# A change to a kernel

A Trainium2 kernel in Tile for eight cores. Each change is traced through the code before it is run; then its result is given, and at the end why.

## The inputs

From the reference program:

~~~python
D_MODEL = 2048
BATCH = 1
SEQ = 256
DEPTH = 2
HEAD_DIM = 128
GRID_W = 64
BLOCK = 128
EPS = 1e-6
NEG_INF = -1e30
NA_HEADS = 8
NA_WIN_R = 8
NA_WIN_C = 16
GQ_HEADS = 8
GKV_HEADS = 2
ROPE_BASE = 10000.0
DIL_GROUPS = ((128, 1), (512, 4), (2048, 16))
DIL_HEADS_PER_GROUP = 4
DIL_HEADS = 12
ALIBI_MAX_EXP = 8.0
WA = NA_HEADS * HEAD_DIM
WB_Q = GQ_HEADS * HEAD_DIM
WB_KV = GKV_HEADS * HEAD_DIM
WC = DIL_HEADS * HEAD_DIM
WC_OUT = DIL_HEADS_PER_GROUP * HEAD_DIM
SPLIT_SIZES = (WA, WA, WA, WB_Q, WB_KV, WB_KV, WC, WC, WC, WA, WB_Q, WC_OUT, 3 * D_MODEL)
N_IN = WA * 4 + WB_Q * 2 + WB_KV * 2 + WC * 3 + WC_OUT + 3 * D_MODEL
kernel_name = "hybrid_gated_parallel_encoder"
_drawn_inputs = setup_float32
def setup_float32(seed: int = 0) -> dict:
    key = jax.random.key(0)
    ks = jax.random.split(key, 12)
    f32 = jnp.float32
    return {
        "x": jax.random.normal(ks[0], (BATCH, SEQ, D_MODEL), f32),
        "pre_norm_g": 1.0 + 0.02 * jax.random.normal(ks[1], (DEPTH, D_MODEL), f32),
        "w_in": jax.random.normal(ks[2], (DEPTH, D_MODEL, N_IN), f32) * D_MODEL ** -0.5,
        "b_gate": 0.1 * jax.random.normal(ks[3], (DEPTH, 3 * D_MODEL), f32),
        "q_norm_g": 1.0 + 0.02 * jax.random.normal(ks[4], (DEPTH, HEAD_DIM), f32),
        "k_norm_g": 1.0 + 0.02 * jax.random.normal(ks[5], (DEPTH, HEAD_DIM), f32),
        "rpb": 0.1 * jax.random.normal(ks[6], (DEPTH, NA_HEADS, 2 * NA_WIN_R - 1, 2 * NA_WIN_C - 1), f32),
        "w_branch_a": jax.random.normal(ks[7], (DEPTH, WA, D_MODEL), f32) * WA ** -0.5,
        "w_branch_b": jax.random.normal(ks[8], (DEPTH, WB_Q, D_MODEL), f32) * WB_Q ** -0.5,
        "w_branch_c": jax.random.normal(ks[9], (DEPTH, WC_OUT, D_MODEL), f32) * WC_OUT ** -0.5,
        "w_out": jax.random.normal(ks[10], (DEPTH, D_MODEL, D_MODEL), f32) * D_MODEL ** -0.5,
        "post_norm_g": 1.0 + 0.02 * jax.random.normal(ks[11], (DEPTH, D_MODEL), f32),
    }
def setup_float32(seed=0):
    import zlib
    import numpy as np
    out = dict(_drawn_inputs(seed))
    spreads = {}
    factors = {'q_norm_g': 8.0, 'k_norm_g': 8.0}
    for name, (base, spread) in spreads.items():
        noise = np.random.default_rng([zlib.crc32(name.encode()), seed]).standard_normal(out[name].shape)
        drawn = base * np.exp(spread * noise) if base else spread * noise
        out[name] = __import__('jax').numpy.asarray(drawn.astype(out[name].dtype))
    for name, factor in factors.items():
        out[name] = (out[name] * factor).astype(out[name].dtype)
    return out
def setup_inputs():
    return {k: jnp.asarray(v).astype(jnp.bfloat16) for k, v in setup_float32(0).items()}
~~~

## The kernel

This version passes the check below. Parts that the changes do not touch are left out, as marked.

~~~python
import contextlib
import ml_dtypes
import numpy as np
import concourse.bass as bass
from concourse import mybir
BF = mybir.dt.bfloat16
F32 = mybir.dt.float32
F16 = mybir.dt.float16
ALU = mybir.AluOpType
ACTF = mybir.ActivationFunctionType
AX = mybir.AxisListType
RG = [list(range(8))]
D = 2048
EPS = 1e-6
SCALE = 128.0 ** -0.5
NEG = -1e30
# ... lines 17 to 26 left out
def _consts():
    cb = np.zeros((128, 512), np.float32)
# ... lines 29 to 39 left out
    cb[:, 256:512] = np.tile(np.where(ok, 0.0, NEG), (2, 4))
    cf = np.zeros((128, 1024), np.float32)
# ... lines 42 to 66 left out
def kernel(tc, ins, outs):
# ... lines 68 to 73 left out
    cb_d = nc.inline_tensor(cbn, name="k_cb")
    cf_d = nc.inline_tensor(cfn, name="k_cf")
    dt_d = nc.inline_tensor(dtn, name="k_dt")
    sl_d = nc.inline_tensor(sln, name="k_sl")
    pid = nc.partition_id()
    half = pid % 2
    sp = pid // 2
# ... lines 81 to 90 left out
    with contextlib.ExitStack() as es:
# ... lines 92 to 95 left out
        cpool = es.enter_context(tc.sbuf_pool(name="cpool", bufs=1))
        wpool = es.enter_context(tc.sbuf_pool(name="wpool", bufs=1))
        ring = es.enter_context(tc.sbuf_pool(name="ring", bufs=3))
        apool = es.enter_context(tc.sbuf_pool(name="apool", bufs=1))
        tpool = es.enter_context(tc.sbuf_pool(name="tpool", bufs=1))
        fpool = es.enter_context(tc.sbuf_pool(name="fpool", bufs=5))
        pp = es.enter_context(tc.psum_pool(name="pp", bufs=3))
        pa = es.enter_context(tc.psum_pool(name="pa", bufs=5))
        def mmt():
            return pp.tile([128, 512], F32, name="mm")
        def att(dt=F32):
            return pa.tile([128, 512 if dt == F32 else 1024], dt, name="at")
# ... lines 108 to 111 left out
        def open_block(outs_, n):
            box["st"] = contextlib.ExitStack()
            box["cc"] = box["st"].enter_context(
                tc.collective(replica_groups=RG, shared_outs=[t[:] for t in outs_], sems=n)
            )
            box["i"] = 0
        def exchange(dst, src, a2a=False, gate=False):
            cc = box["cc"]
            sem = cc.sems[box["i"]]
            box["i"] += 1
            kw = {"rearrange": PAT_A2A} if a2a else {"repeat": PAT_AG if len(src.shape) == 2 else "R p a f -> S p R a f"}
            inc = cc.remote_dma_broadcast_einops(dst, src, remote_sem=sem, **kw)
            g = nc.gpsimd.memset(gtile[:, 0:1], 0.0) if gate else None
            cc.wait_inc(sem, inc, acquire=[dst])
            return g
        wv_in = [w_in[l].rearrange("(k p) n -> p k n", p=128) for l in range(2)]
        def load_c(l, qs, gate=None):
# ... lines 129 to 139 left out
        def load_col(l, name, col, gate=None):
# ... lines 141 to 143 left out
        def load_5(l, gate=None):
            return load_col(l, "w5", (pid % 4) * 128 + quad * 4608 + 4096, gate)
        def load_k(l):
            t = wpool.tile([128, 4, 128], BF, name="wk")
            nc.sync.dma_start(out=t[:], in_=wv_in[l][:, bass.ds((pid % 4) * 4, 4), bass.ds(quad * 128 + 4096, 128)])
            return t
        def load_a(l, qs, gate=None):
            r = []
            col = sp * 1024 + (pid // 6) * 6144 + half * 512
            for q in qs:
                t = wpool.tile([128, 4, 512], BF, name=f"wa{q}")
                after(nc.sync.dma_start(out=t[:], in_=wv_in[l][:, 4 * q : 4 * q + 4, bass.ds(col, 512)]), gate)
                r.append(t)
            return r
        def load_g(l, b, gate=None):
            t = ring.tile([128, 16, 256], BF, name="w")
            after(
                nc.sync.dma_start(out=t[:], in_=wv_in[l][:, :, bass.ds(pid * 256 + 11776 + b * D, 256)]), gate
            )
            return t
        def load_b(l, gate=None):
            wab = ring.tile([128, 16, 256], BF, name="w")
            wbc = wpool.tile([128, 4, 256], BF, name="wbc")
            r = []
            for b in range(3):
                t = wbc[:, :, :] if b == 2 else wab[:, 8 * b : 8 * b + 8, :]
                after(nc.sync.dma_start(out=t, in_=wbr[b][l].rearrange("(k p) n -> p k n", p=128)), gate)
                r.append(t)
            return r
        def load_o(l, gate=None):
            t = ring.tile([128, 16, 256], BF, name="w")
            after(nc.sync.dma_start(out=t[:], in_=w_out[l].rearrange("(k p) n -> p k n", p=128)), gate)
            return t
        xn = apool.tile([128, 2, D], BF, name="xn")
        xv = ins["x"][0].rearrange("(h p) d -> p h d", p=128)
        cb = cpool.tile([128, 512], BF, name="cb")
        cf = cpool.tile([128, 1024], F32, name="cf")
# ... lines 181 to 190 stand in the diff
        nc.gpsimd.dma_start(out=rowsB[18:20, :], in_=ins["k_norm_g"][:, :])
        bgv = ins["b_gate"].rearrange("l (b n) -> (l b) n", b=3)
        for kk in range(2):
            nc.gpsimd.dma_start(
                out=rowsB[4 + 6 * kk : 10 + 6 * kk, :], in_=bgv[:, bass.ds(pid * 256 + kk * 128, 128)]
            )
        Wc = load_c(0, range(4))
        W5 = load_5(0)
# ... lines 199 to 204 stand in the diff
        one1 = cpool.tile([128, 1], BF, name="one1")
        nc.vector.memset(one1[:], 1.0)
        mhalf = cpool.tile([128, 4], F32, name="mhalf")
        nc.vector.memset(mhalf[:], -0.5)
# ... lines 209 to 236 stand in the diff
        ]
        for h in range(2):
            for q in range(4):
                for kk in range(4):
                    k = 4 * q + kk
                    nc.tensor.transpose(
                        tps[q][:, kk, h * 128 : h * 128 + 128], xn[:, h, k * 128 : k * 128 + 128], ident
                    )
            if h == 0:
                colp = att(BF)
# ... lines 247 to 253 stand in the diff
        psr0_ = att()
        for h in range(2):
            dg = tpool.tile([128, 128], F32, name=f"diag{h}")
            nc.vector.tensor_scalar(out=dg[:], in0=identf, scalar1=rs0[:, h : h + 1], scalar2=None, op0=ALU.mult)
# ... lines 258 to 263 stand in the diff
        for k in range(16):
# ... lines 265 to 287 stand in the diff
            cp2 = att(BF)
            nc.tensor.transpose(cp2[:, 0:32], rowsB[:, :], ident[0:32, 0:32])
            nc.vector.tensor_copy(out=cols[:, 32:64], in_=cp2[:, 0:32])
            nc.vector.tensor_scalar(out=bgh[:], in0=cols[:, 36:48], scalar1=0.5, scalar2=None, op0=ALU.mult)
        def setup_bias():
            for l in range(2):
                pj = att()
                nc.tensor.matmul(
                    pj[:], lhsT=cb[:, 128:256], rhs=skew[:, l, :, :].rearrange("p a f -> p (a f)"), start=True, stop=True
                )
                for hh in range(2):
                    nc.vector.scalar_tensor_tensor(
                        out=biasA[:, l, hh * 256 : hh * 256 + 256],
                        in0=pj[:, hh * 256 : hh * 256 + 256],
                        scalar=1.0 / SCALE,
                        in1=cb[:, 256:512],
                        op0=ALU.mult,
                        op1=ALU.add,
                    )
        def silu2(z, dst, tag):
            n = dst.shape[-1]
            th = tpool.tile([128, 256], F32, name="th" + tag)
            nc.scalar.activation(th[:, 0:n], z, ACTF.Tanh, scale=0.5)
            nc.vector.scalar_tensor_tensor(out=dst, in0=th[:, 0:n], scalar=1.0, in1=z, op0=ALU.add, op1=ALU.mult)
        def vnat(vts, name):
            n = len(vts)
            v = tpool.tile([128, n * 2, 128], F16, name=name)
            pv = att(F16)
            for g, vt in enumerate(vts):
                for kb in range(2):
                    o = (g * 2 + kb) * 128
                    nc.tensor.transpose(pv[:, o : o + 128], vt[:, kb * 128 : kb * 128 + 128], identh[:])
            nc.scalar.copy(out=v[:].rearrange("p a f -> p (a f)"), in_=pv[:, 0 : n * 256])
            return v
        def soft(S, nh, nkeys, vfn, zs, dst, scale, tag):
# ... lines 323 to 334 left out
            for h in range(nh):
                nc.scalar.activation(
# ... lines 337 to 339 left out
                    bias=nm[:, h : h + 1],
                    scale=SCALE if scale is None else scale[:, h : h + 1],
                    accum_out=sm[:, h : h + 1],
# ... lines 343 to 371 left out
            while zs not in ready:
                yield
            nc.vector.scalar_tensor_tensor(
                out=dst, in0=py[:, 0:w], scalar=0.25, in1=ready[zs][:], op0=ALU.mult, op1=ALU.mult
            )
        def proj(ps, w, src, start=True, stop=True, f0=0, fn=256):
            for k in range(16):
                nc.tensor.matmul(
                    ps, lhsT=w[:, k, :], rhs=src[:, k, :], start=(start and k == 0), stop=(stop and k == 15)
                )
                if k % 8 == 7:
                    yield
        ready = {}
        x1v = x0T[:].bitcast(F16)
        st = None
        for l in range(2):
            ready.clear()
            recC = apool.tile([128, 8, 256], F16, name="recC")
            all5 = apool.tile([128, 8, 256], F16, name="all5")
            recA = apool.tile([128, 8, 256], F16, name="recA")
            yA = apool.tile([128, 8, 256], F16, name="yA")
            yB = apool.tile([128, 8, 256], F16, name="yB")
            yC = apool.tile([128, 8, 128], F16, name="yC")
            mall = [apool.tile([128, 8, 2, 128], F16, name=f"mall{h}") for h in range(2)]
            dsts = [recC, all5, recA, yA, yB, yC] + mall
# ... lines 397 to 409 stand in the diff
                    nc.tensor.matmul(
                        psc[s // 2][:, (s % 2) * 256 : (s % 2) * 256 + 256],
                        lhsT=Wc[k // 4][:, k % 4, s * 128 : s * 128 + 128],
                        rhs=hT[:, k, :],
                        start=(k == 0 and s % 2 == 0),
                        stop=(k == 15 and s % 2 == 1),
                    )
            sendC = apool.tile([128, 8, 256], F16, name="sendC")
# ... lines 418 to 424 stand in the diff
                    )
            gC = exchange(recC[:], sendC[:], a2a=True, gate=(l == 1))
            if l == 1:
                Wz = load_col(1, "wz", sp * 128 + 11264, gC)
            ps5 = mmt()
            for _ in proj(ps5[:, 0:256], W5, hT):
                pass
            send5 = apool.tile([128, 256], F16, name="send5")
            nc.scalar.copy(out=send5[:], in_=ps5[:, 0:256])
            g5 = exchange(all5[:], send5[:], gate=True)
# ... lines 435 to 447 stand in the diff
            def units():
                nonlocal Wg, Wc, Wb
                psa = [mmt(), mmt()]
                for k in range(16):
                    for s in range(4):
                        nc.tensor.matmul(
                            psa[s // 2][:, (s % 2) * 256 : (s % 2) * 256 + 256],
                            lhsT=Wa[k // 4][:, k % 4, s * 128 : s * 128 + 128],
                            rhs=hT[:, k, :],
# ... lines 457 to 459 left out
                    if k % 2 == 1 and k < 15:
                        yield
                for s in range(2):
                    eng = nc.vector.tensor_copy if s == 0 else nc.scalar.copy
                    eng(out=sendA[:, bass.ds(half * 4 + 2 * s, 2), :], in_=psa[s][:].rearrange("p (a f) -> p a f", a=2))
                gA = exchange(recA[:], sendA[:], a2a=True, gate=(l == 1))
                if l == 1:
                    Wg += [load_g(1, 1, gA), load_g(1, 2, gA)]
                yield
                if l == 0:
                    psk = att()
                    for part in range(2):
                        hsrc = (hT, hlo)[part]
                        for k in range(4):
                            nc.tensor.matmul(
                                psk[:, 0:256],
                                lhsT=Wk[:, k, :],
                                rhs=hsrc[:, bass.ds((pid % 4) * 4 + k, 1), :].rearrange("p o f -> p (o f)"),
# ... lines 478 to 495 left out
                psz = mmt()
                for k in range(16):
                    nc.tensor.matmul(
                        psz[:, 0:128],
                        lhsT=Wz[:, k, :],
                        rhs=hT[:, k, bass.ds(half * 128, 128)],
# ... lines 502 to 504 left out
                szc = tpool.tile([128, 128], F32, name="szc")
                silu2(psz[:, 0:128], szc[:], "c")
                ready["c"] = szc
                yield
                psb = mmt()
                yield from proj(psb[:, 0:256], Wzb, hT)
                szb = tpool.tile([128, 256], F32, name="szb")
                silu2(psb[:, 0:256], szb[:], "b")
                ready["b"] = szb
                for b in range(3):
                    ps = mmt()
                    for k in range(16):
                        for s in range(2):
                            nc.tensor.matmul(
                                ps[:, s * 256 : s * 256 + 256],
                                lhsT=Wg[b][:, k, s * 128 : s * 128 + 128],
                                rhs=hT[:, k, :],
                                start=(k == 0 and s == 0),
                                stop=(k == 15 and s == 1),
                            )
                        if k % 4 == 3 and k < 15:
                            yield
# ... lines 527 to 533 stand in the diff
                    yield
            def chain_b():
                while "q" not in ready:
                    yield
                qb32 = ready["q"]
                sq = fpool.tile([128, 512], F32, name="f2k")
                qn = fpool.tile([128, 512], F32, name="f2k")
                qr = fpool.tile([128, 2, 256], F32, name="f2k")
                rq = tpool.tile([128, 4], F32, name="rq")
                rsc = tpool.tile([128, 2], F32, name="rsc")
                for s in range(2):
                    if s == 1:
                        while box["round"] < kround:
                            yield
                        src = tpool.tile([128, 256], F32, name="kb32")
                        flat = lambda i: kall[:, bass.ds(quad * 4 + i, 1), :].rearrange("p o f -> p (o f)")
                        if l == 0:
                            nc.vector.tensor_tensor(out=src[:], in0=flat(0), in1=flat(1), op=ALU.add)
                            nc.vector.tensor_tensor(out=src[:], in0=src[:], in1=flat(2), op=ALU.add)
                            nc.vector.tensor_tensor(out=src[:], in0=src[:], in1=flat(3), op=ALU.add)
                        else:
                            nc.vector.tensor_copy(
                                out=src[:], in_=all5[:, bass.ds(quad, 1), :].rearrange("p o f -> p (o f)")
                            )
                    else:
                        src = qb32
                    sl_ = slice(s * 256, s * 256 + 256)
                    nc.scalar.activation(sq[:, sl_], src[:], ACTF.Square)
                    nc.vector.tensor_scalar(
                        out=qn[:, sl_],
                        in0=src[:],
                        scalar1=cols[:, 48 + 2 * s + l : 49 + 2 * s + l],
# ... lines 566 to 586 left out
                    else:
                        nc.vector.tensor_tensor(out=sq[:, sl_], in0=sq[:, sl_], in1=qn[:, sl_], op=ALU.add)
                        dgs = []
                        for h in range(2):
                            dg = tpool.tile([128, 128], F32, name=f"diag{h}")
# ... lines 592 to 612 left out
                def vf():
                    vbT = tpool.tile([128, 256], F16, name="vbT")
                    nc.vector.tensor_copy(
                        out=vbT[:], in_=all5[:, bass.ds(quad + 2, 1), :].rearrange("p o f -> p (o f)")
                    )
                    return vnat([vbT[:]], "vb")
                ysb = apool.tile([128, 256], F16, name="ysb")
                yield from soft(pS[:].rearrange("p (h f) -> p h f", h=2), 2, 256, vf, "b", ysb[:], rsc, "b")
                box["gB"] = exchange(yB[:], ysb[:], gate=True)
            def chain_c():
                pS0, pS1 = att(), att()
                SC = tpool.tile([128, 1, 768], F32, name="SC")
                for g in range(3):
                    o = pS0[:, g * 256 : g * 256 + 256] if g < 2 else pS1[:, 0:256]
                    nc.tensor.matmul(
                        o, lhsT=recC[:, g, bass.ds(half * 128, 128)], rhs=recC[:, 3 + g, :], start=True, stop=True
                    )
                    nc.vector.scalar_tensor_tensor(
                        out=SC[:, 0, g * 256 : g * 256 + 256],
                        in0=dtab[:, g * 256 : g * 256 + 256],
                        scalar=slp[:, g : g + 1],
                        in1=o,
                        op0=ALU.mult,
                        op1=ALU.add,
                    )
                yield
                def vf():
                    vcT = tpool.tile([128, 256], F16, name="vcT")
                    nc.vector.tensor_copy(
                        out=vcT[:], in_=all5[:, bass.ds(sp + 4, 1), :].rearrange("p o f -> p (o f)")
                    )
                    return vnat([recC[:, 6, :], recC[:, 7, :], vcT[:]], "vc")
                ysc = apool.tile([128, 128], F16, name="ysc")
# ... lines 646 to 651 stand in the diff
                    in_=recA[:].rearrange("p (t u) f -> p t u f", u=2)[:, :, bass.ds(quad, 1), :].rearrange(
                        "p t o f -> p t (o f)"
                    ),
                )
                sza = tpool.tile([128, 256], F32, name="sza")
                ready["a"] = sza
                yield
                pS = att()
                for h in range(2):
                    nc.tensor.matmul(
                        pS[:, h * 256 : h * 256 + 256],
                        lhsT=hA[:, 0, h * 128 : h * 128 + 128],
                        rhs=hA[:, 1, :],
# ... lines 665 to 667 left out
                SA = fpool.tile([128, 512], F32, name="f2k")
                nc.vector.tensor_tensor(out=SA[:], in0=pS[:], in1=biasA[:, l, :], op=ALU.add)
                silu2(hA[:, 3, :], sza[:], "a")
                yield
                ysa = apool.tile([128, 256], F16, name="ysa")
                yield from soft(
# ... lines 674 to 676 left out
                    lambda: vnat([hA[:, 2, :]], "va"),
# ... lines 678 to 681 left out
                )
                exchange(yA[:], ysa[:])
            tg = apool.tile([128, 3, 2, 256], F32, name="tg")
            Wb = None
            fill = units()
            for _ in range(4 if l else 9):
# ... lines 688 to 694 stand in the diff
            rnd = 0
            done = False
            while live or starts or not done:
                box["round"] = rnd
                if rnd in starts:
# ... lines 700 to 707 left out
            if l == 1:
                x1n = apool.tile([128, 2, D], F16, name="hT")
                for h in range(2):
                    for q in range(4):
                        tp = pp.tile([128, 512], F16, name="mm")
                        for kk in range(4):
                            k = 4 * q + kk
                            nc.tensor.transpose(
                                tp[:, kk * 128 : kk * 128 + 128], x1v[:, k, h * 128 : h * 128 + 128], identh[:]
                            )
                        (nc.scalar.copy if q % 2 else nc.vector.tensor_copy)(
                            out=x1n[:, h, q * 512 : q * 512 + 512], in_=tp[:]
# ... lines 720 to 766 stand in the diff
                usends, sqss = [], []
                def stats(h):
                    pst = att()
                    for s in range(3):
                        for blk in range(2):
                            nc.tensor.matmul(
                                pst[:, s : s + 1],
                                lhsT=sqss[h][:, s, blk * 128 : blk * 128 + 128],
                                rhs=one1[:],
# ... lines 776 to 784 stand in the diff
                    for k in range(16):
                        for s in range(2):
                            nc.tensor.matmul(
                                po[:, s * 128 : s * 128 + 128],
                                lhsT=Wo[:, k, s * 128 : s * 128 + 128],
                                rhs=mall[h][:, k // 2, k % 2, :],
                                start=(k == 0 and s == 0),
                                stop=(k == 15 and s == 1),
                            )
                    usend = apool.tile([128, 2, 128], F16, name=f"usend{h}")
                    for s in range(2):
# ... lines 796 to 804 stand in the diff
                    nc.scalar.activation(sqs[:, 0, :], po[:, 0:256], ACTF.Square)
                    nc.vector.tensor_tensor(
                        out=sqs[:, 1, :].rearrange("p (a f) -> p a f", a=2),
                        in0=usend[:],
                        in1=x0T[:, bass.ds(pid * 2, 2), hs],
# ... lines 810 to 867 stand in the diff
                    po = mmt()
                    for k in range(16):
                        nc.tensor.matmul(
                            po[:, 0:256],
                            lhsT=mall[h][:, k // 2, k % 2, :],
                            rhs=Wo[:, k, :],
                            start=(k == 0),
# ... lines 875 to 881 stand in the diff
                    exchange(fall[h][:], fsend[:])
                box["st"].close()
                ov = out[0].rearrange("(h p) d -> p h d", p=128)
                for h in range(2):
                    r3 = tpool.tile([128, 1], F32, name=f"a1{h}")
                    nc.vector.tensor_reduce(
                        out=r3[:], in_=fall[h][:, :, 128:129].rearrange("p r f -> p f r"), axis=AX.X, op=ALU.add
                    )
                    rstd_of(r3[:], r3[:])
# ... lines 891 to 904 stand in the diff
~~~

## The check

Each version is built for the chip and then run in the instruction-level simulator with its race detector on. The run must end, and the outputs must be finite and agree with the reference within bounds. A version can fail by a data race, a semaphore race, a deadlock, NaN or inf, wrong values, a read of memory that it has not written, or a refusal by the build. The simulator fills memory that was never written with NaN and refuses most reads of bytes that still belong to an earlier tile. Tile gives a tile its slot at its first write; tiles of one tag take their slots in the order in which the code first writes them, while other ready work may be reordered; a deadlock over slots is found when the kernel is built.

## Change 1, to the kernel above

~~~diff
--- before.py
+++ after.py
@@ -181,10 +181,10 @@
         rowsA = cpool.tile([32, 128], BF, name="rowsA")
         rowsB = cpool.tile([32, 128], BF, name="rowsB")
         nc.sync.dma_start(out=xn[:, 0, :], in_=xv[:, 0, :])
+        nc.sync.dma_start(out=cb[:], in_=cb_d[:, :])
+        nc.sync.dma_start(out=xn[:, 1, :], in_=xv[:, 1, :])
         nc.sync.dma_start(out=rowsA[:], in_=ins["pre_norm_g"].rearrange("l (k p) -> (l k) p", p=128))
-        nc.scalar.dma_start(out=cb[:], in_=cb_d[:, :])
-        nc.scalar.dma_start(out=xn[:, 1, :], in_=xv[:, 1, :])
-        nc.scalar.dma_start(out=cf[:, 0:512], in_=cf_d[:, 0:512])
+        nc.sync.dma_start(out=cf[:, 0:512], in_=cf_d[:, 0:512])
         nc.vector.memset(rowsB[:], 0.0)
         nc.gpsimd.dma_start(out=rowsB[0:4, :], in_=ins["post_norm_g"].rearrange("l (k p) -> (l k) p", p=128))
         nc.gpsimd.dma_start(out=rowsB[16:18, :], in_=ins["q_norm_g"][:, :])
@@ -199,6 +199,23 @@
         Wa = load_a(0, range(4))
         Wk = load_k(0)
         Wq = load_col(0, "wq", pid * 128 + 3072)
+        nc.sync.dma_start(out=cf[:, 512:1024], in_=cf_d[:, 512:1024])
+        dtab = cpool.tile([128, 768], BF, name="dtab")
+        nc.sync.dma_start(out=dtab[:], in_=dt_d[bass.ds(half, 1), :, :].rearrange("o p f -> (o p) f"))
+        slp = cpool.tile([128, 4], F32, name="slp")
+        nc.sync.dma_start(out=slp[:], in_=sl_d[bass.ds(sp, 1), :, :].rearrange("o p f -> (o p) f"))
+        skew = tpool.tile([128, 2, 2, 256], BF, name="hA")
+        rt = ins["rpb"][:, :, :, :]
+        for l in range(2):
+            for hh in range(2):
+                for r2 in range(2):
+                    r = 2 * hh + r2
+                    src = bass.AP(rt.tensor, l * 465 + (7 - r) * 31 - 48, [[1, 64], [31, 4], [1, 64]])
+                    nc.sync.dma_start(
+                        out=skew[r2 * 64 : r2 * 64 + 64, l, hh, :].rearrange("p (a c) -> p a c", a=4), in_=src
+                    )
+        g2row = cpool.tile([128, 256], BF, name="g2row")
+        nc.sync.dma_start(out=g2row[:], in_=ins["post_norm_g"][1:2, :].to_broadcast([128, 256]))
         ident = cb[:, 0:128]
         identf = cf[:, 0:128]
         onesf = cf[:, 128:256]
@@ -209,28 +226,29 @@
         warm = cpool.tile([128, 1], F32, name="warm")
         nc.scalar.activation(warm[:], mhalf[:, 0:1], ACTF.Tanh)
         sendA = apool.tile([128, 8, 256], F16, name="sendA")
-        nc.vector.memset(sendA[:], 0.0)
+        nc.gpsimd.memset(sendA[:], 0.0)
         def rstd_of(dst, src):
             n = dst.shape[-1]
             nc.vector.tensor_scalar(out=dst, in0=src, scalar1=1.0 / D, scalar2=EPS, op0=ALU.mult, op1=ALU.add)
             nc.gpsimd.tensor_tensor(out=dst, in0=dst, in1=mhalf[:, 0:n], op=ALU.pow)
         junk = apool.tile([128, D], BF, name="mall0")
         junk2 = apool.tile([128, D], BF, name="mall1")
-        sxp = cpool.tile([128, 2], F32, name="sxp")
+        sxp = cpool.tile([128, 4], F32, name="sxp")
         sx = cpool.tile([128, 2], F32, name="sx")
-        nc.scalar.activation(junk[:], xn[:, 0, :], ACTF.Square, accum_out=sx[:, 0:1])
-        nc.scalar.activation(junk2[:, 0:1024], xn[:, 1, 0:1024], ACTF.Square, accum_out=sxp[:, 0:1])
+        for h, jk in enumerate((junk, junk2)):
+            nc.scalar.activation(
+                jk[:, 0:1024], xn[:, h, 0:1024], ACTF.Square, accum_out=sxp[:, h : h + 1]
+            )
+            nc.vector.scalar_tensor_tensor(
+                out=jk[:, 1024:2048],
+                in0=xn[:, h, 1024:2048],
+                scalar=1.0,
+                in1=xn[:, h, 1024:2048],
+                op0=ALU.mult,
+                op1=ALU.mult,
+                accum_out=sxp[:, 2 + h : 3 + h],
+            )
         identh = cpool.tile([128, 128], F16, name="identh")
-        nc.vector.tensor_copy(out=identh[:], in_=ident)
-        nc.vector.scalar_tensor_tensor(
-            out=junk2[:, 1024:2048],
-            in0=xn[:, 1, 1024:2048],
-            scalar=1.0,
-            in1=xn[:, 1, 1024:2048],
-            op0=ALU.mult,
-            op1=ALU.mult,
-            accum_out=sxp[:, 1:2],
-        )
         x0T = apool.tile([128, 16, 256], BF, name="x0T")
         tps = [
             pp.tile([128, 4, 256], BF, name="mm") if q < 2 else pa.tile([128, 4, 256], BF, name="at") for q in range(4)
@@ -247,7 +265,7 @@
                 nc.tensor.transpose(colp[:, 0:32], rowsA[:, :], ident[0:32, 0:32])
                 cols = cpool.tile([128, 64], F32, name="cols")
                 nc.vector.tensor_copy(out=cols[:, 0:32], in_=colp[:, 0:32])
-        nc.vector.tensor_tensor(out=sx[:, 1:2], in0=sxp[:, 0:1], in1=sxp[:, 1:2], op=ALU.add)
+        nc.vector.tensor_tensor(out=sx[:], in0=sxp[:, 0:2], in1=sxp[:, 2:4], op=ALU.add)
         rs0 = cpool.tile([128, 2], F32, name="rs0")
         rstd_of(rs0[:], sx[:])
         nc.scalar.copy(out=x0T[:, 0:4, :], in_=tps[0][:])
@@ -258,6 +276,7 @@
             nc.tensor.matmul(psr0_[:, h * 128 : h * 128 + 128], lhsT=onesf, rhs=dg[:], start=True, stop=True)
         rb0 = tpool.tile([128, 256], F32, name="rb0")
         nc.vector.tensor_copy(out=rb0[:], in_=psr0_[:, 0:256])
+        nc.vector.tensor_copy(out=identh[:], in_=ident)
         for q in range(1, 4):
             nc.scalar.copy(out=x0T[:, 4 * q : 4 * q + 4, :], in_=tps[q][:])
         hT = apool.tile([128, 16, 256], F16, name="hT")
@@ -265,23 +284,6 @@
             nc.vector.scalar_tensor_tensor(
                 out=hT[:, k, :], in0=x0T[:, k, :], scalar=cols[:, k : k + 1], in1=rb0[:], op0=ALU.mult, op1=ALU.mult
             )
-        nc.gpsimd.dma_start(out=cf[:, 512:1024], in_=cf_d[:, 512:1024])
-        dtab = cpool.tile([128, 768], BF, name="dtab")
-        nc.gpsimd.dma_start(out=dtab[:], in_=dt_d[bass.ds(half, 1), :, :].rearrange("o p f -> (o p) f"))
-        slp = cpool.tile([128, 4], F32, name="slp")
-        nc.gpsimd.dma_start(out=slp[:], in_=sl_d[bass.ds(sp, 1), :, :].rearrange("o p f -> (o p) f"))
-        skew = tpool.tile([128, 2, 2, 256], BF, name="SC")
-        rt = ins["rpb"][:, :, :, :]
-        for l in range(2):
-            for hh in range(2):
-                for r2 in range(2):
-                    r = 2 * hh + r2
-                    src = bass.AP(rt.tensor, l * 465 + (7 - r) * 31 - 48, [[1, 64], [31, 4], [1, 64]])
-                    nc.gpsimd.dma_start(
-                        out=skew[r2 * 64 : r2 * 64 + 64, l, hh, :].rearrange("p (a c) -> p a c", a=4), in_=src
-                    )
-        g2row = cpool.tile([128, 256], BF, name="g2row")
-        nc.gpsimd.dma_start(out=g2row[:], in_=ins["post_norm_g"][1:2, :].to_broadcast([128, 256]))
         bgh = cpool.tile([128, 12], F32, name="bgh")
         biasA = cpool.tile([128, 2, 512], F32, name="biasA")
         def setup_cols():
@@ -397,13 +399,25 @@
             if l == 0:
                 kall = apool.tile([128, 8, 256], F32, name="xn")
                 uT = [apool.tile([128, 8, 2, 128], F16, name=f"uT{h}") for h in range(2)]
-                sall = [cpool.tile([128, 8, 3], F32, name=f"sall{h}") for h in range(2)]
-                dsts += [kall] + uT + sall
-                open_block(dsts, 13)
+                sall = cpool.tile([128, 8, 6], F32, name="sall")
+                dsts += [kall, sall] + uT
+                open_block(dsts, 12)
             else:
                 fall = [apool.tile([128, 8, 129], F32, name=f"uT{h}") for h in range(2)]
                 dsts += fall
                 open_block(dsts, 10)
+            if l == 0:
+                hlo = ring.tile([128, 16, 256], F16, name="w")
+                prev = None
+                for k in range(17):
+                    if k < 16:
+                        h32 = fpool.tile([128, 256], F32, name="f2k")
+                        nc.vector.scalar_tensor_tensor(
+                            out=h32[:], in0=x0T[:, k, :], scalar=cols[:, k : k + 1], in1=rb0[:], op0=ALU.mult, op1=ALU.mult
+                        )
+                    if prev is not None:
+                        nc.vector.tensor_tensor(out=hlo[:, k - 1, :], in0=prev[:], in1=hT[:, k - 1, :], op=ALU.subtract)
+                    prev = h32
             psc = [mmt(), mmt()]
             for k in range(16):
                 for s in range(4):
@@ -418,7 +432,7 @@
             for s in range(2):
                 for s2 in range(2):
                     p_ = 2 * s + s2
-                    eng = nc.vector.tensor_copy if s == 0 else nc.scalar.copy
+                    eng = nc.vector.tensor_copy if s == 0 and l == 1 else nc.scalar.copy
                     eng(
                         out=sendC[:, 2 * p_ : 2 * p_ + 2, :],
                         in_=psc[s][:, s2 * 256 : s2 * 256 + 256].unsqueeze(1).to_broadcast([128, 2, 256]),
@@ -435,13 +449,6 @@
             if l == 0:
                 Wzb = load_col(0, "wzb", pid * 128 + 10240, g5)
                 Wz = load_col(0, "wz", sp * 128 + 11264, g5)
-                hlo = ring.tile([128, 16, 256], F16, name="w")
-                for k in range(16):
-                    h32 = fpool.tile([128, 256], F32, name="f2k")
-                    nc.vector.scalar_tensor_tensor(
-                        out=h32[:], in0=x0T[:, k, :], scalar=cols[:, k : k + 1], in1=rb0[:], op0=ALU.mult, op1=ALU.mult
-                    )
-                    nc.vector.tensor_tensor(out=hlo[:, k, :], in0=h32[:], in1=hT[:, k, :], op=ALU.subtract)
                 Wg = []
             else:
                 Wg = [load_g(1, 0, g5)]
@@ -527,7 +534,7 @@
                     for s in range(2):
                         c = s * 6 + l * 3 + b
                         nc.scalar.activation(
-                            tg[:, b, s, :], ps[:, s * 256 : s * 256 + 256], ACTF.Tanh, bias=bgh[:, c : c + 1], scale=0.5
+                            tg[:, (0, 2, 1)[b], s, :], ps[:, s * 256 : s * 256 + 256], ACTF.Tanh, bias=bgh[:, c : c + 1], scale=0.5
                         )
                     if b == 0:
                         Wb = load_b(l)
@@ -646,6 +653,9 @@
                 yield from soft(SC[:], 1, 768, vf, "c", ysc[:], None, "c")
                 exchange(yC[:], ysc[:])
             def chain_a():
+                if l == 0:
+                    setup_bias()
+                    yield
                 hA = tpool.tile([128, 4, 256], F16, name="hA")
                 nc.vector.tensor_copy(
                     out=hA[:],
@@ -688,7 +698,6 @@
                 next(fill)
             if l == 0:
                 setup_cols()
-                setup_bias()
             starts = {0: chain_c, 5 if l == 0 else 9: chain_a, 4 if l == 0 else 7: chain_b}
             kround = 9 if l == 0 else 7
             live = []
@@ -720,47 +729,55 @@
                         )
             for h in range(2):
                 hs = slice(h * 128, h * 128 + 128)
-                pc, pab = mmt(), mmt()
-                for k in range(4):
-                    for s in range(2):
+                pac, pb = mmt(), mmt()
+                for s in range(2):
+                    for k in range(4):
                         nc.tensor.matmul(
-                            pc[:, s * 128 : s * 128 + 128],
+                            pac[:, (2 + s) * 128 : (3 + s) * 128],
                             lhsT=Wb[2][:, k, s * 128 : s * 128 + 128],
                             rhs=yC[:, 2 * k + h, :],
                             start=(k == 0 and s == 0),
-                            stop=(k == 3 and s == 1),
-                        )
-                for b in range(2):
-                    for k in range(8):
-                        for s in range(2):
-                            nc.tensor.matmul(
-                                pab[:, (2 * b + s) * 128 : (2 * b + s) * 128 + 128],
-                                lhsT=Wb[b][:, k, s * 128 : s * 128 + 128],
-                                rhs=(yA, yB)[b][:, k, hs],
-                                start=(b == 0 and k == 0 and s == 0),
-                                stop=(b == 1 and k == 7 and s == 1),
-                            )
-                mc = fpool.tile([128, 2, 128], F32, name="f2k")
+                            stop=False,
+                        )
+                for k in range(8):
+                    for s in range(2):
+                        nc.tensor.matmul(
+                            pac[:, s * 128 : s * 128 + 128],
+                            lhsT=Wb[0][:, k, s * 128 : s * 128 + 128],
+                            rhs=yA[:, k, hs],
+                            start=False,
+                            stop=(k == 7 and s == 1),
+                        )
+                for k in range(8):
+                    for s in range(2):
+                        nc.tensor.matmul(
+                            pb[:, s * 128 : s * 128 + 128],
+                            lhsT=Wb[1][:, k, s * 128 : s * 128 + 128],
+                            rhs=yB[:, k, hs],
+                            start=(k == 0 and s == 0),
+                            stop=(k == 7 and s == 1),
+                        )
+                mac = fpool.tile([128, 2, 2, 128], F32, name="f2k")
                 nc.vector.scalar_tensor_tensor(
-                    out=mc[:],
+                    out=mac[:],
+                    in0=tg[:, 0:2, :, hs],
+                    scalar=1.0,
+                    in1=pac[:].rearrange("p (b s f) -> p b s f", b=2, s=2),
+                    op0=ALU.add,
+                    op1=ALU.mult,
+                )
+                nc.vector.tensor_tensor(out=mac[:, 0], in0=mac[:, 0], in1=mac[:, 1], op=ALU.add)
+                mb = fpool.tile([128, 2, 128], F32, name="f2k")
+                nc.vector.scalar_tensor_tensor(
+                    out=mb[:],
                     in0=tg[:, 2, :, hs],
                     scalar=1.0,
-                    in1=pc[:, 0:256].rearrange("p (s f) -> p s f", s=2),
+                    in1=pb[:, 0:256].rearrange("p (s f) -> p s f", s=2),
                     op0=ALU.add,
                     op1=ALU.mult,
                 )
-                mab = fpool.tile([128, 2, 2, 128], F32, name="f2k")
-                nc.vector.scalar_tensor_tensor(
-                    out=mab[:],
-                    in0=tg[:, 0:2, :, hs],
-                    scalar=1.0,
-                    in1=pab[:].rearrange("p (b s f) -> p b s f", b=2, s=2),
-                    op0=ALU.add,
-                    op1=ALU.mult,
-                )
-                nc.vector.tensor_tensor(out=mc[:], in0=mc[:], in1=mab[:, 0], op=ALU.add)
                 msend = apool.tile([128, 2, 128], F16, name=f"msend{h}")
-                nc.vector.tensor_tensor(out=msend[:], in0=mc[:], in1=mab[:, 1], op=ALU.add)
+                nc.vector.tensor_tensor(out=msend[:], in0=mb[:], in1=mac[:, 0], op=ALU.add)
                 gm = exchange(mall[h][:], msend[:], gate=(h == 1 and l == 0))
             if l == 0:
                 Wc = Wc + load_c(1, range(2, 4), gm)
@@ -776,9 +793,8 @@
                                 start=(blk == 0),
                                 stop=(blk == 1),
                             )
-                    ssend = cpool.tile([128, 3], F32, name=f"ssend{h}")
-                    nc.vector.tensor_copy(out=ssend[:], in_=pst[:, 0:3])
-                    return exchange(sall[h][:], ssend[:], gate=(h == 1))
+                    nc.vector.tensor_copy(out=ssend[:].rearrange("p (s h) -> p s h", h=2)[:, :, h], in_=pst[:, 0:3])
+                ssend = cpool.tile([128, 6], F32, name="ssend")
                 for h in range(2):
                     hs = slice(h * 128, h * 128 + 128)
                     po = mmt()
@@ -796,9 +812,9 @@
                         nc.scalar.activation(
                             usend[:, s, :], po[:, s * 128 : s * 128 + 128], ACTF.Copy, scale=cols[:, 32 + s : 33 + s]
                         )
+                    exchange(uT[h][:], usend[:])
                     if h == 1:
                         stats(0)
-                    exchange(uT[h][:], usend[:])
                     sqs = tpool.tile([128, 3, 256], BF, name=("Pc", "PTc")[h])
                     sqss.append(sqs)
                     us = usend[:].rearrange("p a f -> p (a f)")
@@ -810,58 +826,73 @@
                         op=ALU.mult,
                     )
                     nc.vector.tensor_tensor(out=sqs[:, 2, :], in0=us, in1=us, op=ALU.mult)
-                gs = stats(1)
+                stats(1)
+                gs = exchange(sall[:], ssend[:], gate=True)
                 W5 = load_5(1, gs)
                 Wa = load_a(1, range(4), gs)
                 Wq = load_col(1, "wq", pid * 128 + 3072, gs)
                 Wzb = load_col(1, "wzb", pid * 128 + 10240, gs)
                 box["st"].close()
                 hT = apool.tile([128, 16, 256], F16, name="hT")
-                for h in range(2):
-                    hs = slice(h * 128, h * 128 + 128)
-                    st = tpool.tile([128, 4], F32, name=f"st{h}")
-                    r2 = tpool.tile([128, 2], F32, name=f"r2{h}")
-                    a1 = tpool.tile([128, 1], F32, name=f"a1{h}")
-                    nc.vector.tensor_reduce(
-                        out=st[:, 0:3], in_=sall[h][:, :, 0:3].rearrange("p r f -> p f r"), axis=AX.X, op=ALU.add
-                    )
-                    rstd_of(r2[:, 0:1], st[:, 0:1])
-                    nc.vector.tensor_tensor(out=a1[:], in0=st[:, 2:3], in1=r2[:, 0:1], op=ALU.mult)
-                    nc.vector.scalar_tensor_tensor(
-                        out=a1[:], in0=st[:, 1:2], scalar=2.0, in1=a1[:], op0=ALU.mult, op1=ALU.add
-                    )
-                    nc.vector.scalar_tensor_tensor(
-                        out=a1[:], in0=a1[:], scalar=r2[:, 0:1], in1=sx[:, h : h + 1], op0=ALU.mult, op1=ALU.add
-                    )
-                    rstd_of(r2[:, 1:2], a1[:])
-                    rbs = tpool.tile([128, 2, 128], F16, name=f"rbs{h}")
+                st = tpool.tile([128, 6], F32, name="st")
+                r2 = tpool.tile([128, 2], F32, name="r2")
+                rs1 = tpool.tile([128, 2], F32, name="rs1")
+                nc.vector.tensor_reduce(out=st[:], in_=sall[:].rearrange("p r f -> p f r"), axis=AX.X, op=ALU.add)
+                rstd_of(r2[:], st[:, 0:2])
+                rbs = tpool.tile([128, 2, 256], F16, name="rbs")
+                def bcast(v, j):
+                    ps = att()
+                    for h in range(2):
+                        dg = tpool.tile([128, 128], F32, name=f"diag{h}")
+                        nc.vector.tensor_scalar(
+                            out=dg[:], in0=identf, scalar1=v[:, h : h + 1], scalar2=None, op0=ALU.mult
+                        )
+                        nc.tensor.matmul(ps[:, h * 128 : h * 128 + 128], lhsT=onesf, rhs=dg[:], start=True, stop=True)
+                    nc.scalar.copy(out=rbs[:, j, :], in_=ps[:, 0:256])
+                bcast(r2, 0)
+                nc.vector.tensor_tensor(out=rs1[:], in0=st[:, 4:6], in1=r2[:], op=ALU.mult)
+                nc.vector.scalar_tensor_tensor(
+                    out=rs1[:], in0=st[:, 2:4], scalar=2.0, in1=rs1[:], op0=ALU.mult, op1=ALU.add
+                )
+                nc.vector.tensor_tensor(out=rs1[:], in0=rs1[:], in1=r2[:], op=ALU.mult)
+                nc.vector.tensor_tensor(out=rs1[:], in0=rs1[:], in1=sx[:], op=ALU.add)
+                rstd_of(rs1[:], rs1[:])
+                def x1_of(c):
+                    tmp = tpool.tile([128, 2, 256], F16, name=("Pa", "PTa")[c % 2])
+                    for h in range(2):
+                        hs = slice(h * 128, h * 128 + 128)
+                        nc.vector.tensor_tensor(
+                            out=tmp[:, :, hs],
+                            in0=uT[h][:, c],
+                            in1=rbs[:, 0:1, hs].to_broadcast([128, 2, 128]),
+                            op=ALU.mult,
+                        )
+                    nc.vector.tensor_tensor(
+                        out=x1v[:, 2 * c : 2 * c + 2, :], in0=tmp[:], in1=x0T[:, 2 * c : 2 * c + 2, :], op=ALU.add
+                    )
+                def h1_of(c):
+                    tm2 = tpool.tile([128, 2, 256], F16, name=("Pb", "PTb")[c % 2])
+                    nc.vector.tensor_tensor(
+                        out=tm2[:],
+                        in0=x1v[:, 2 * c : 2 * c + 2, :],
+                        in1=rbs[:, 1:2, :].to_broadcast([128, 2, 256]),
+                        op=ALU.mult,
+                    )
                     for j in range(2):
-                        dg = tpool.tile([128, 128], F32, name=f"diag{j}")
-                        nc.vector.tensor_scalar(
-                            out=dg[:], in0=identf, scalar1=r2[:, j : j + 1], scalar2=None, op0=ALU.mult
-                        )
-                        ps = att()
-                        nc.tensor.matmul(ps[:, 0:128], lhsT=onesf, rhs=dg[:], start=True, stop=True)
-                        nc.scalar.copy(out=rbs[:, j, :], in_=ps[:, 0:128])
-                    uv = uT[h][:].rearrange("p r a f -> p (r a) f")
-                    for c in range(4):
-                        ks = slice(4 * c, 4 * c + 4)
-                        tmp = tpool.tile([128, 4, 128], F16, name=("Pa", "PTa")[c % 2])
-                        nc.vector.tensor_tensor(
-                            out=tmp[:], in0=uv[:, ks, :], in1=rbs[:, 0:1, :].to_broadcast([128, 4, 128]), op=ALU.mult
-                        )
-                        nc.vector.tensor_tensor(
-                            out=x1v[:, ks, hs], in0=tmp[:], in1=x0T[:, ks, hs], op=ALU.add
-                        )
-                        tm2 = tpool.tile([128, 4, 128], F16, name=("Pb", "PTb")[c % 2])
-                        nc.vector.tensor_tensor(
-                            out=tm2[:], in0=x1v[:, ks, hs], in1=rbs[:, 1:2, :].to_broadcast([128, 4, 128]), op=ALU.mult
-                        )
-                        for j in range(4):
-                            k = 4 * c + j
-                            nc.scalar.activation(
-                                hT[:, k, hs], tm2[:, j, :], ACTF.Copy, scale=cols[:, 16 + k : 17 + k]
+                        k = 2 * c + j
+                        if c == 0:
+                            nc.vector.tensor_scalar(
+                                out=hT[:, k, :], in0=tm2[:, j, :], scalar1=cols[:, 16 + k : 17 + k], scalar2=None, op0=ALU.mult
                             )
+                        else:
+                            nc.scalar.activation(hT[:, k, :], tm2[:, j, :], ACTF.Copy, scale=cols[:, 16 + k : 17 + k])
+                x1_of(0)
+                bcast(rs1, 1)
+                x1_of(1)
+                for c in range(8):
+                    h1_of(c)
+                    if c < 6:
+                        x1_of(c + 2)
             else:
                 for h in range(2):
                     fsend = apool.tile([128, 129], F32, name=f"fsend{h}")
@@ -875,7 +906,7 @@
                             stop=(k == 15),
                         )
                     nc.vector.tensor_tensor(
-                        out=fsend[:].bitcast(F16)[:, 0:256], in0=po[:, 0:256], in1=g2row[:], op=ALU.mult
+                        out=fsend[:, 0:128].bitcast(F16), in0=po[:, 0:256], in1=g2row[:], op=ALU.mult
                     )
                     fj = tpool.tile([128, 256], BF, name=("va", "vb")[h])
                     nc.scalar.activation(fj[:], po[:, 0:256], ACTF.Square, accum_out=fsend[:, 128:129])
@@ -891,14 +922,18 @@
                     fv = fall[h][:].bitcast(F16)
                     for c in range(2):
                         yo = fpool.tile([128, 4, 256], BF, name="f2k")
-                        nc.vector.scalar_tensor_tensor(
+                        yt = fpool.tile([128, 4, 256], F16, name="f2k")
+                        fc = fv[:, 4 * c : 4 * c + 4, 0:256]
+                        if c == 0:
+                            nc.vector.tensor_scalar(out=yt[:], in0=fc, scalar1=r3[:], scalar2=None, op0=ALU.mult)
+                        else:
+                            nc.scalar.activation(yt[:], fc, ACTF.Copy, scale=r3[:])
+                        nc.vector.tensor_tensor(
                             out=yo[:],
-                            in0=fv[:, 4 * c : 4 * c + 4, 0:256],
-                            scalar=r3[:],
+                            in0=yt[:],
                             in1=x1n[:, h, c * 1024 : c * 1024 + 1024].rearrange("p (a f) -> p a f", a=4),
-                            op0=ALU.mult,
-                            op1=ALU.add,
-                        )
-                        (nc.sync if c == 0 else nc.scalar).dma_start(
+                            op=ALU.add,
+                        )
+                        nc.sync.dma_start(
                             out=ov[:, h, c * 1024 : c * 1024 + 1024], in_=yo[:].rearrange("p a f -> p (a f)")
                         )
~~~

### Trace

**Step 1. The hunks, in order.**
- Loads: `cb`, `xn[:, 1]` and `cf[:, 0:512]` move from the scalar queue to sync.
- `cf[:, 512:1024]`, `dtab`, `slp`, `skew`, `g2row` move from gpsimd to sync and earlier. `skew` moves from tpool tag "SC" to "hA".
- `sendA` memset goes to gpsimd. `sxp` grows to 4 columns and the squares are split by halves. `identh` is written later.
- `sall` becomes one [128,8,6] tile, and the block opens 12 semaphores, not 13.
- `hlo` (ring "w") moves ahead of the C projection with a skewed loop of 17.
- `sendC` copies change engine. `tg` is stored in order (0,2,1).
- `setup_bias` moves into `chain_a`, with one extra yield.
- The merge uses banks `pac` and `pb`, and tiles `mac` and `mb` in "f2k".
- Statistics use one `ssend`, sent once. The residual/norm step is rebuilt with `bcast`, `x1_of`, `h1_of`.
- `fsend` slices before the bitcast. The final output passes through `yt`.

**Step 2. The moved loads.** Can the sync queue carry them? The Trainium skill ties a casting DMA to GpSimd, so dtypes matter. `skew` and `g2row` are BF and their inputs are bf16 by `setup_inputs`. `cf` was already loaded without a cast on scalar. `dtab` is BF and `slp` F32; the lines giving `dtn` and `sln` their dtypes are left out, so those two stay unconfirmed. The skew source offset is least at l=0, r=3: 4*31-48 = 76. At l=1, r=0 it starts at 634 and ends at 634+63+93+63 = 853, below 930. `dtab`, `slp`, `skew` and `g2row` are created in the moved code, and `cf`, `half` and `sp` are defined above it.

**Step 3. Does sharing "hA" damage `skew`?** It is 2*2*256*2 = 2048 bytes; `hA` is 4*256*2 = 2048. `skew` is read only by the matmuls in `setup_bias`. At l=0 `chain_a` runs `setup_bias()`, yields, then creates `hA` and writes it with `tensor_copy`. So the last reader of the slot is coded before the next first write. "SC" is now free for `chain_c`.

**Step 4. `biasA` and PSUM.** Its reader is `SA = pS + biasA[:, l, :]`, later in the same generator; at l=1 the tile persists. Each `pj` is drained by two vector instructions coded immediately, so it holds an "at" slot only briefly. `chain_c`'s `pS0` and `pS1` are drained into `SC` before its first yield. Parts of `soft` are left out, but a waiting `py` takes one slot, and nothing printed shows five slots waiting on `pj`. The extra yield delays `yA`; `exchange` takes its semaphore index in trace order, alike on all cores.

**Step 5. First statistics.** h=0 writes `sxp[:,0]` and `sxp[:,2]`; h=1 writes 1 and 3. `sx = sxp[:,0:2] + sxp[:,2:4]` pairs them properly. `junk` is 4096 bytes and fits mall's 8*2*128*2 = 4096. `identh` is written before any `vnat`. `sendA`'s zeroing on GpSimd touches SBUF only, and Tile orders it before the copies.

**Step 6. The `hlo` loop.** k=0 makes h32(0) and subtracts nothing. k=1 makes h32(1) and writes `hlo[0]` from h32(0). k=8 writes `hlo[7]`. k=16 makes none, `prev` is h32(15), and `hlo[15]` is written. Two "f2k" tiles live at once, out of 5. Ring "w" has no printed earlier user at l=0, and `rb0`, `x0T`, `hT` are complete.

**Step 7. Semaphore count at l=0.** C, 5 and A make 3; the K exchange, whose line is left out, makes 4; yB, yC, yA make 7; two mall make 9; two uT make 11; `sall` makes 12. The former second `sall` send explains 13. At l=1: 3+3+2+2 = 10.

**Step 8. The merge banks.** Does `start=False` on A's columns add stale data? In `pac` the first matmul is s=0, k=0 with start, clearing the whole bank's bits on all four quadrants, as the Trainium skill's PSUM page states. C s=1 then finds clear bits at columns 384–511 and overwrites; A's k=0 does likewise at 0–127 and 128–255. No second start occurs in that bank. `pb` has its own start. Every output spans 128 partitions, and the matmuls land in program order.

Does the gate order match? b=0 stores to 0, b=1 to 2, b=2 to 1. So `tg[:,0:2]` is (A, C), facing `pac` columns 0–255 = A and 256–511 = C. `tg[:,2]` is B, facing `pb`. The sum `mb + mac[:,0]` holds all three. `mac` is 2048 bytes, fitting the slot, and each vector instruction has one PSUM input.

**Step 9. Statistics exchange.** `ssend` is created before either call; the closure resolves then. stats(h) writes columns 0+h, 2+h, 4+h, so both calls fill all six before the send. `stats(0)` uses `sqss[0]`, appended in the first trip. After the reduction, st[0:2], [2:4] and [4:6] are the sums of u², ux and ux's g-scaled square term in the old order of 0, 1, 2. The old formula (2*s1 + s2*r)*r + sx is reproduced over both halves. `rstd_of` with two columns fits `mhalf`.

**Step 10. Residual.** `bcast` writes two disjoint column ranges, each a single start/stop matmul; the second start clears only bits. `rbs[:,0]` precedes `x1_of(0)`, and `rbs[:,1]` precedes `h1_of(0)`. `uT[h][:, c]` is [128,2,128], channels 2c and 2c+1, matching the former flattening. The loop: x1 of 0 and 1 first; c=0 does h1(0), x1(2); c=3 does h1(3), x1(5); c=5 does h1(5), x1(7); c=7 does h1(7). Each h1 follows its x1. `x1v` overwrites `x0T` at identical addresses and width, elementwise. Scratch stays 1024 bytes per tile.

**Step 11. Tail.** `fsend[:, 0:128].bitcast(F16)` yields 256 halves with the row step doubled to 258, so the receiver's `0:256` view agrees; column 128 still holds the sum. The last dimension has unit step. `yt` is [128,4,256] F16, 2048 bytes, written before `yo` reads it. c=1 uses a per-partition `scale=r3[:]`, a form ACTIVATE takes. Four "f2k" tiles per half turn over 5 slots, released by the add and the store.

**Step 12. Weighing.** No printed line gives a fault. What remains open is the unseen dtypes in step 2 and the slots in `soft`. The riskiest new access is A's accumulation into `pac` with no start of its own; it is closed by `start=(k == 0 and s == 0)` on the first C matmul in the bank. The forecast is a pass.

Verdict before the run: it passes the check (chance of passing: 84 in 100).

### Result

The version passed the check.

## Why change 1 passed

A near version deadlocked:

~~~text
concourse.bass_interp.DeadlockException: Deadlock detected!
Tile SC_535 (needed by I-537, InstTensorScalarPtr from kernel.py::637) is waiting for a slot of tag 'SC' (without tag= or offset=, a tile's tag is its name) of pool 'tpool' (bufs=1); all of that tag's slots are held by SC_171.
Tile w_606 (needed by I-607, InstDMACopy from kernel.py::161) is waiting for a slot of tag 'w' (without tag= or offset=, a tile's tag is its name) of pool 'ring' (bufs=3); all of that tag's slots are held by w_292, w_525, w_527.
If the tiles on a line above must be live at the same time, raise bufs= for their tag or give some of them another tag.
[cut]
~~~

From that version to this one:

~~~diff
--- before.py
+++ after.py
@@ -205,5 +205,5 @@
         slp = cpool.tile([128, 4], F32, name="slp")
         nc.sync.dma_start(out=slp[:], in_=sl_d[bass.ds(sp, 1), :, :].rearrange("o p f -> (o p) f"))
-        skew = tpool.tile([128, 2, 2, 256], BF, name="SC")
+        skew = tpool.tile([128, 2, 2, 256], BF, name="hA")
         rt = ins["rpb"][:, :, :, :]
         for l in range(2):
~~~

The easiest place to break was the parking slot of `skew`, because `setup_bias` moved from before the round loop into `chain_a`. `starts` opens `chain_c` at round 0 and `chain_a` at round 5 for l=0, so the skew reads now come after `chain_c` first writes its tile `SC`. Tag "SC" of `tpool` has bufs=1.

What keeps it right is `skew = tpool.tile([128, 2, 2, 256], BF, name="hA")`. The next "hA" tile is created in `chain_a` itself, after `setup_bias()` and a `yield`; both tiles take 2048 bytes.

The near version differs only in that name. There SC_535, the tile that `chain_c` writes, waited for SC_171; renaming `skew` alone removed the wait, so SC_171 is `skew`. A likely way round the cycle: `chain_c` needs `SC` before its softmax and before any "at" tile that the softmax feeds; `pj`, another "at" tile, is coded later, and only its matmuls free `skew`. The lines of `soft` that would confirm this are left out. The waiting w_606, with the ring held by w_292, w_525 and w_527, is likely a consequence.

The deciding rule, stated under "The check", is that tiles of one tag are first written in code order. The message shows the one-slot hold. The old kernel also used "SC", but ran `setup_bias()` before any chain started.

The trace in hindsight. Step 3 decided it: it found the reader of `skew` coded before the next "hA" write, and noted "SC" free for `chain_c`. It did not work out that keeping "SC" would deadlock.

One step is false. Step 9 calls the third statistic "ux's g-scaled square term"; `in0=us, in1=us` makes it the square of `usend`, that is, of u scaled by g. The second statistic, which the step calls "ux", carries g too, since it multiplies `usend` by `x0T`. The formula given there is still right.

Steps 2 and 4 left the table dtypes and the slots inside `soft` open, as those lines are not printed, and the count in step 7 also rested on the K exchange, whose line is left out. The pass settles these for the build and the simulator; the chip was not run.

To carry over. When the reader of a preloaded tile is moved later, check every first write of its slot's tag that the code now places before that reader, above all in a pool with bufs=1.
